# Hybrid transformer: modulation, delta-rule scan, mixers, cross attention, SwiGLU

A Trainium2 kernel in raw Bass, and a series of changes to it. Each change is traced through the code, then its result is given.

Each engine has a Python queue (`Eng`): `do` appends an instruction that increments the engine's semaphore and returns a token, and `wait` puts the waits for the tokens passed to it in front of the next instruction. Weights arrive in blocks of 1024 columns through four raw slots; ScalarE rounds a block to an F32R `hi`, VectorE subtracts to form `lo`, and TensorE adds three products per weight tile in PSUM. PSUM banks, `tmp` tiles and other small tiles rotate through `Ring` objects whose slots' `free` lists hold the tokens of the last users. SBUF tiles lie at fixed word offsets that later phases reuse, and `border = P.all()` collects the marks of the four compute engines so that a new phase can wait for the old one. `block1` runs modulation, two norms and, for each `hg`, projections by `chunk` and a delta-rule scan.

## The inputs

The reference program's inputs, by name, type and shape:

~~~text
x: float32 [1, 512, 1024]
c: float32 [1, 1024]
ctx: float32 [1, 256, 1024]
c_ctx: float32 [1024]
norm1_g: float32 [1, 1024]
norm2_g: float32 [1, 1024]
w_mod: float32 [1, 1024, 6144]
b_mod: float32 [1, 6144]
ffn_w_in: float32 [1, 1024, 5632]
ffn_conv_w: float32 [1, 3, 2816]
ffn_conv_b: float32 [1, 2816]
ffn_w_out: float32 [1, 2816, 1024]
gdn_w_in: float32 [1, 1024, 4128]
gdn_conv_w: float32 [1, 5, 3072]
gdn_a_log: float32 [1, 2, 8]
gdn_dt_bias: float32 [1, 2, 8]
gdn_norm_g: float32 [1, 128]
gdn_w_out: float32 [1, 1024, 1024]
mlstm_w_in: float32 [0, 1024, 3104]
mlstm_gate_b: float32 [0, 2, 2, 8]
mlstm_norm_g: float32 [0, 128]
mlstm_w_out: float32 [0, 1024, 1024]
attn_w_in: float32 [0, 1024, 1536]
attn_q_norm_g: float32 [0, 128]
attn_k_norm_g: float32 [0, 128]
attn_w_out: float32 [0, 1024, 1024]
final_norm_g: float32 [1024]
mem_2: float32 [1, 256, 1024]
w_in_2: float32 [2, 1024, 8608]
g_mix_2: float32 [2, 1024]
a_gq_2: float32 [2, 384]
a_gkv_2: float32 [2, 256]
a_wuq_2: float32 [2, 384, 768]
a_wukv_2: float32 [2, 256, 1024]
b_lb_2: float32 [2, 2, 1024]
b_gout_2: float32 [2, 64]
c_sink_2: float32 [2, 8]
rel_bias_2: float32 [32, 8]
w_br_a_2: float32 [2, 512, 1024]
w_br_b_2: float32 [2, 512, 1024]
w_br_c_2: float32 [2, 512, 1024]
w_out_2: float32 [2, 1024, 1024]
g_x_2: float32 [2, 1024]
g_mem_2: float32 [2, 1024]
x_wq_2: float32 [2, 1024, 1024]
x_wkv_2: float32 [2, 1024, 2048]
x_wo_2: float32 [2, 1024, 1024]
g_ffn_2: float32 [2, 1024]
f_w1_2: float32 [2, 1024, 2816]
f_w3_2: float32 [2, 1024, 2816]
f_w2_2: float32 [2, 2816, 1024]
g_final_2: float32 [1024]
~~~

## The kernel

This version passes the check below. Parts that the changes do not touch are left out, as marked.

~~~python
import math
import numpy as np
import concourse.mybir as mybir
F32 = mybir.dt.float32
F32R = mybir.dt.float32r
ALU = mybir.AluOpType
ACT = mybir.ActivationFunctionType
AXX = mybir.AxisListType.X
EPS = 1e-6
BL = 1024
NRAW = 4
NHI = 3
FF = 2816
WIN_COLS = {}
_o = 0
for _n, _w in (("cq", 384), ("ckv", 256), ("kr", 32), ("bq", 1024), ("bff", 1024), ("bfb", 1024), ("bi", 512),
               ("bg", 512), ("q", 512), ("k", 128), ("v", 128), ("ga", 1024), ("gb", 1024), ("gc", 1024)):
    WIN_COLS[_n] = _o
    _o += _w
def const_table():
    i = np.arange(128)
    cols = {}
    parts = []
    def add(name, a):
        cols[name] = (sum(p.shape[1] for p in parts), a.shape[1])
        parts.append(np.ascontiguousarray(a, np.float32))
# ... lines 27 to 51 left out
def level_table():
    i = np.arange(128)
    r, c = i[:, None], i[None, :]
    out = []
    for d in range(2):
        for b in (1, 2, 4, 8, 16, 32, 64):
            pair = (r // (2 * b)) == (c // (2 * b))
            low = pair & ((r // b) % 2 == 1) & ((c // b) % 2 == 0)
            m = low if d == 0 else low.T
            out.append(np.where(m, -1.0, 0.0))
    return np.concatenate(out, 1).astype(np.float32)
# ... lines 63 to 86 left out
def pack_vectors(a):
    cols, n = vec_specs()
    out = np.zeros((128, n), np.float32)
    def put(name, v):
        o, w = cols[name]
        out[:v.shape[0], o:o + w] = v
    def fold(v):
        return np.asarray(v).reshape(-1, 128).T
# ... lines 95 to 111 left out
    for l in range(2):
# ... lines 113 to 115 left out
        put(f"gout{l}", np.tile(np.asarray(a["b_gout_2"][l]), 2)[:, None])
# ... lines 117 to 121 left out
def pack_weights(a, plan, nblk):
    out = np.zeros((nblk, 128, BL), np.float32)
    for blk, off, (name, l, r0, cols), n in plan:
        w = np.asarray(a[name])[l] if l is not None else np.asarray(a[name])
        out[blk, :, off:off + n] = (w[r0:r0 + 128] if isinstance(r0, int) else w[r0])[:, cols]
    return out
class Eng:
    def __init__(self, sem):
        self.sem, self.n, self.q, self.seen = sem, 0, [], {}
    def wait(self, *toks):
        for t in toks:
            if t is None:
                continue
            if isinstance(t, list):
                self.wait(*t)
                continue
            sem, v = t
            key = id(sem)
            if self.seen.get(key, 0) < v:
                self.seen[key] = v
                self.q.append(("w", sem, v))
    def do(self, fn, *toks):
        self.wait(*toks)
        self.n += 1
        self.q.append(["i", fn, True])
        return (self.sem, self.n)
    def quiet(self, fn, *toks):
        self.wait(*toks)
        self.q.append(["i", fn, False])
    def mark(self):
        for it in reversed(self.q):
            if it[0] == "i":
                if not it[2]:
                    it[2] = True
                    self.n += 1
                return (self.sem, self.n)
        return None
    def emit(self, e):
        for it in self.q:
            if it[0] == "w":
                e.wait_ge(it[1], it[2])
            elif it[0] == "d":
                it[1](e).then_inc(it[2], 16)
            else:
                ins = it[1](e)
                if it[2]:
                    ins.then_inc(self.sem, 1)
class Slot:
    def __init__(self, ap):
        self.ap, self.free, self.held = ap, [], False
class Ring:
    def __init__(self, slots):
        self.slots, self.i = slots, 0
    def get(self):
        while True:
            s = self.slots[self.i % len(self.slots)]
            self.i += 1
            if not s.held:
                return s
    def hold(self):
        s = self.get()
        s.held = True
        return s
class Tile:
    pass
def bc4(ap, n=4):
    p, w = ap.shape
    return ap.unsqueeze(1).broadcast_to([p, n, w])
def bcl(ap, w):
    p, n = ap.shape
    return ap.unsqueeze(2).broadcast_to([p, n, w])
class Prog:
    def __init__(self, nc, ctx, d):
        self.nc, self.ctx, self.d = nc, ctx, d
        S = lambda n: ctx.enter_context(nc.semaphore(n))
# ... lines 197 to 199 left out
        self.banks = Ring([Slot(ctx.enter_context(nc.psum_tensor(f"ps{i}", [128, 512], F32))[:, :]) for i in range(8)])
# ... lines 201 to 226 left out
        self.raw = self.sb("wraw", self.RAWO, [128, NRAW, BL])
        self.wlo = self.sb("wlo", self.RAWO, [128, NRAW, BL], F32R)
        self.whi = self.sb("whi", self.HIO, [128, NHI, BL], F32R)
        self.x = self.sb("x", self.X, [128, 8, 512])
# ... lines 231 to 234 left out
    def sb(self, name, off, shape, dt=F32):
        self.nsb += 1
        n = 1
        for s in shape[1:]:
            n *= s
        if hasattr(self, "END"):
            assert off + n <= self.END, (name, off, n, self.END)
        t = self.nc.alloc_sbuf_tensor_at(f"{name}_{self.nsb}", shape, dt, offset=self.base + 4 * off, align_bytes=4)
        return t[tuple(slice(None) for _ in shape)]
    def con(self, name):
        o, w = self.ccols[name]
        return self.CON[:, o:o + w]
    def vec(self, name):
        o, w = self.vcols[name]
        return self.VEC[:, o:o + w]
    def all(self):
        return [self.pe.mark(), self.act.mark(), self.dve.mark(), self.pool.mark()] + self.io
    def a(self, out, in_, func, *toks, bias=0.0, scale=1.0, acc=None):
        if acc is None:
            return self.act.do(lambda e: e.activation(out, in_, func, bias=bias, scale=scale), *toks)
        return self.act.do(lambda e: e.activation(out, in_, func, bias=bias, scale=scale, accum_out=acc), *toks)
    def tt(self, eng, out, a, b, op, *toks):
        return eng.do(lambda e: e.tensor_tensor(out, a, b, op), *toks)
    def ts(self, eng, out, a, s1, op0, *toks, s2=None, op1=None):
        if op1 is None:
            return eng.do(lambda e: e.tensor_scalar(out, a, s1, None, op0), *toks)
        return eng.do(lambda e: e.tensor_scalar(out, a, s1, s2, op0, op1), *toks)
    def stt(self, out, a, s, op0, b, op1, *toks):
        return self.dve.do(lambda e: e.scalar_tensor_tensor(out=out, in0=a, scalar=s, in1=b, op0=op0, op1=op1), *toks)
    def cp(self, eng, out, a, *toks):
        if eng is self.act:
            return self.a(out, a, ACT.Copy, *toks)
        return eng.do(lambda e: e.tensor_copy(out, a), *toks)
    def mm(self, out, lhsT, rhs, start, stop, *toks, skip=False):
        self.pe.quiet(lambda e: e.matmul(out, lhsT, rhs, start=start, stop=stop, skip_group_check=skip), *toks)
    def tr(self, out, in_, *toks):
        k = in_.shape[0]
        idn = self.con("id")[0:k, 0:k]
        self.pe.quiet(lambda e: e.transpose(out, in_, idn), *toks)
    def load(self, out, in_, *toks):
        self.sp.wait(*toks)
        sem = self.ctx.enter_context(self.nc.semaphore(f"s_ld{self.n_ld}"))
        self.n_ld += 1
        self.sp.q.append(("d", lambda e: e.dma_start(out, in_), sem))
        return (sem, 16)
    def store(self, out, in_, *toks):
        self.sp.wait(*toks)
        self.sp.q.append(("d", lambda e: e.dma_start(out, in_), self.s_st))
        self.n_st += 16
        return (self.s_st, self.n_st)
    def _issue(self, b):
        s = b % NRAW
        self.sp.wait(self.pe_done.get(b - NRAW))
        dst = self.raw[:, s, :]
        self.sp.q.append(("d", lambda e: e.dma_start(dst, self.wd[b]), self.wsem[s]))
        self.dmat[b] = (self.wsem[s], 16 * (b // NRAW + 1))
    def _split(self, b):
        hi, raw, lo = self.whi[:, b % NHI, :], self.raw[:, b % NRAW, :], self.wlo[:, b % NRAW, :]
        t = self.a(hi, raw, ACT.Copy, self.dmat[b], self.pe_done.get(b - NHI))
        t2 = self.tt(self.dve, lo, raw, hi.bitcast(F32), ALU.subtract, t, self.dmat[b])
        self.splitt[b] = [t, t2]
    def take(self, key, n):
        if self.off + n > BL:
            if self.blk < 0:
                for b in range(NRAW):
                    self._issue(b)
                self._split(0)
                self._split(1)
                self.blk = 0
            else:
                self.pe_done[self.blk] = self.pe.mark()
                self.blk += 1
                self._issue(self.blk + NRAW - 1)
                self._split(self.blk + 1)
            self.off = 0
        t = Tile()
        t.hi = self.whi[:, self.blk % NHI, self.off:self.off + n]
        t.lo = self.wlo[:, self.blk % NRAW, self.off:self.off + n]
        t.toks = self.splitt[self.blk]
        self.plan.append((self.blk, self.off, key, n))
        self.off += n
        return t
    def proj(self, keys, rhs, *toks, kt=None):
        nk = len(keys)
        for k, key in enumerate(keys):
            w = self.take(key, 128)
            for out, his, los in rhs:
                self.mm(out, w.hi, his[k], k == 0, False, w.toks, *toks, kt and kt[k])
                self.mm(out, w.hi, los[k], False, False)
                self.mm(out, w.lo, his[k], False, k == nk - 1)
        return self.pe.mark()
    def projT(self, keys, n, outs, his, los, *toks, kt=None):
        nk = len(keys)
        for k, key in enumerate(keys):
            w = self.take(key, n)
            for c, (out, first) in enumerate(outs):
                h, l = his[k][:, c * 128:(c + 1) * 128], los[k][:, c * 128:(c + 1) * 128]
                self.mm(out, h, w.hi, k == 0 and first, False, w.toks, *toks, kt and kt[k], skip=True)
                self.mm(out, l, w.hi, False, False, skip=True)
                self.mm(out, h, w.lo, False, k == nk - 1, skip=True)
        return self.pe.mark()
    def rroot(self, out, tmp, src, scale, *toks):
        n = out.shape[1]
        t = self.ts(self.dve, tmp, src, scale, ALU.mult, *toks, s2=EPS, op1=ALU.add)
        return self.tt(self.pool, out, tmp, self.con("mhalf")[:, 0:n], ALU.pow, t), t
    def rms(self, *a, **kw):
        return self.finish(self.rms_steps(*a, **kw))
    def finish(self, g):
        while True:
            try:
                next(g)
            except StopIteration as e:
                return e.value
    def rms_steps(self, xs, T, D, gains, dst, sq, *toks, shifts=None, pre=None, late=None):
        P, nk, nt = self, len(xs), T // 128
        ts = [pre]
        if pre is None:
            ts = []
            for k in range(nk):
                if k % 2 == 0:
                    ts.append(P.a(sq[k], xs[k], ACT.Square, *toks))
                else:
                    ts.append(P.tt(P.dve, sq[k], xs[k], xs[k], ALU.mult, *toks))
            yield
        b = P.banks.get()
        for c in range(nt):
            for k in range(len(ts)):
                P.mm(b.ap[:, c:c + 1], sq[k][:, c * 128:(c + 1) * 128], P.con("ones")[:, 0:1], k == 0, k == len(ts) - 1,
                     ts[k], b.free)
        tp = P.pe.mark()
        sm = P.sml.get()
        r, te = P.rroot(sm.ap[:, 0:nt], sm.ap[:, 8:8 + nt], b.ap[:, 0:nt], 1.0 / D, tp, sm.free)
        b.free = [te]
        yield
        b = P.banks.get()
        for c in range(nt):
            P.mm(b.ap[:, c * 128:(c + 1) * 128], sm.ap[:, c:c + 1].broadcast_to([128, 128]), P.con("id"), True, True,
                 r, b.free)
        tp = P.pe.mark()
        sm.free = [tp]
        outs, last = [None] * nk, None
        vs = {}
        for k in range(nk + 1):
            if k < nk:
                g = gains[:, k:k + 1]
                s = None if dst[0] == "f32" else P.tmp.get()
                v = dst[1][k] if s is None else s.ap[:, 0:T]
                last = P.stt(v, xs[k], g, ALU.mult, b.ap[:, 0:T], ALU.mult, tp, s and s.free, late, *toks)
                vs[k] = s, v, last
                outs[k] = [last]
            if k == 0 or dst[0] == "f32":
                continue
            s, v, tv = vs[k - 1]
            hi, lo = dst[1][k - 1], dst[2][k - 1]
            if shifts is None:
                t1 = P.a(hi, v, ACT.Copy, tv, tp)
                t2 = P.tt(P.dve if k % 2 else P.pool, lo, v, hi.bitcast(F32), ALU.subtract, t1, tv)
            else:
                sh = shifts[:, k - 1:k]
                t1 = P.a(hi, v, ACT.Identity, tv, tp, bias=sh)
                t2 = P.stt(lo, v, sh, ALU.add, hi.bitcast(F32), ALU.subtract, t1, tv)
            s.free = [t1, t2]
            outs[k - 1] = [t1, t2]
        b.free = [last]
        return outs
    def squares(self, border, off=None):
        o = self.WORK if off is None else off
        self.acc = self.sb("acc", o, [128, 512])
        self.accs = Ring([Slot(self.sb("accs", o + 512 + 512 * i, [128, 512])) for i in range(2)])
        self.acct = None
        self.accb = border
    def square(self, j, t):
        P = self
        if j == 0:
            P.acct = P.a(P.acc, P.x[:, j, :], ACT.Square, t, P.accb)
            return
        s = P.accs.get()
        t1 = P.a(s.ap, P.x[:, j, :], ACT.Square, t, s.free, P.accb)
        P.acct = P.tt(P.dve, P.acc, P.acc, s.ap, ALU.add, t1, P.acct)
        s.free = [P.acct]
    def split(self, hi, lo, src, *toks, eng=None):
        t1 = self.a(hi, src, ACT.Copy, *toks)
        t2 = self.tt(eng or self.dve, lo, src, hi.bitcast(F32), ALU.subtract, t1, *toks)
        return [t1, t2]
    def setup(self):
        P, d = self, self.d
        t = [P.load(P.CON, d["consts"]), P.load(P.VEC, d["vecs"]), P.load(P.x, d["xT"])]
        P.lvl = P.sb("lvl", P.BIAS, [128, 14, 128])
        t.append(P.load(P.lvl, d["levels"].rearrange("p (a b) -> p a b", b=128)))
        P.t0 = t
        m = P.MISC
        P.modv = P.sb("modv", m, [128, 48, 2])
        P.gain = P.sb("gain", m + 96, [128, 4, 8])
        P.svec = P.sb("svec", m + 144, [128, 8, 2])
        P.shi = P.sb("shi", m + 160, [128, 8, 2], F32R)
        P.slo = P.sb("slo", m + 176, [128, 8, 2], F32R)
        P.lb = P.sb("lb", m + 192, [128, 2, 2, 2, 8])
        P.lbt = P.sb("lbt", m + 256, [128, 6, 16])
        P.sml = Ring([Slot(P.sb("sml", m + 384 + 64 * i, [128, 64])) for i in range(8)])
        P.ps = P.sb("pst", m + 896, [128, 256])
        for e in (P.pe, P.act, P.dve, P.pool):
            e.wait(t)
    def mod_group(self, g):
        P = self
        b = P.banks.get()
        for k in range(8):
            w = P.take(("w_mod", 0, k * 128, slice(g * 512, g * 512 + 512)), 512)
            P.mm(b.ap[0:2, :], P.shi[:, k, :], w.hi, k == 0, False, w.toks, b.free, P.t_s)
            P.mm(b.ap[0:2, :], P.slo[:, k, :], w.hi, False, False)
            P.mm(b.ap[0:2, :], P.shi[:, k, :], w.lo, False, k == 7)
        row = P.mrow.get()
        t = P.cp(P.act, row.ap, b.ap[0:2, :], P.pe.mark(), row.free)
        b.free = [t]
        yield
        b = P.banks.get()
        for c in range(4):
            P.tr(b.ap[:, 2 * c:2 * c + 2], row.ap[:, c * 128:c * 128 + 128], t, b.free)
        tp = P.pe.mark()
        row.free = [tp]
        t = P.tt(P.dve, P.modv[:, 4 * g:4 * g + 4, :], b.ap[:, 0:8].rearrange("p (c v) -> p c v", v=2),
                 bcl(P.vec("b_mod")[:, 4 * g:4 * g + 4], 2), ALU.add, tp)
        b.free = [t]
        P.t_mod = t
    def block1(self):
        P, d = self, self.d
        W = P.WORK
        P.setup()
        cc = P.VEC[:, P.vcols["c"][0]:P.vcols["c"][0] + 16].rearrange("p (v k) -> p k v", v=2)
        t = P.a(P.svec, cc, ACT.Sigmoid)
        t = P.tt(P.dve, P.svec, P.svec, cc, ALU.mult, t)
        P.t_s = P.split(P.shi, P.slo, P.svec, t)
        HHI = P.sb("hhi", W, [128, 8, 512], F32R)
        HLO = P.sb("hlo", W + 4096, [128, 8, 512], F32R)
        HSQ = P.sb("hsq", W, [128, 8, 512])
        CHI = P.sb("chi", W + 8192, [128, 8, 256], F32R)
        CLO = P.sb("clo", W + 10240, [128, 8, 256], F32R)
        CSQ = P.sb("csq", W + 8192, [128, 8, 256])
        QT = P.sb("qt", W + 12288, [128, 4, 512])
        KT = P.sb("kt", W + 14336, [128, 4, 768])
        KM = P.sb("km", W + 17408, [128, 6, 512])
        VM = P.sb("vm", W + 20480, [128, 6, 512])
        SS = P.sb("ss", W + 23552, [128, 2, 512])
        G = W + 24576
        bar = P.sb("bar", G, [128, 6, 2, 2, 8])
        beta = P.sb("beta", G + 192, [128, 6, 2, 8])
        gg = P.sb("gg", G + 288, [128, 6, 2, 8])
        tmpa = P.sb("tmpa", G + 384, [128, 6, 2, 8])
        tmpb = P.sb("tmpb", G + 480, [128, 6, 2, 8])
        ex = P.sb("ex", G + 576, [128, 3, 6, 2, 8])
        nbe = P.sb("nbe", G + 864, [128, 6, 2, 8])
        ea = P.sb("ea", G + 960, [128, 2, 8])
        U = W + 25600
        P.tmp = Ring([Slot(P.sb("tmp", U + 4096 + 512 * i, [128, 512])) for i in range(4)])
        CT = P.sb("ctxt", U, [128, 8, 256])
        OT = P.sb("ot", P.X, [128, 8, 512])
        tc = P.load(CT, d["ctxT"])
        ks = range(8)
        P.mrow = Ring([Slot(P.sb("mrow", W + 12288 + 512 * i, [2, 512])) for i in range(2)])
        tg = []
        norms = [P.rms_steps([CT[:, k, :] for k in ks], 256, 1024, P.gain[:, 1, :],
                             ("split", [CHI[:, k, :] for k in ks], [CLO[:, k, :] for k in ks]),
                             [CSQ[:, k, :] for k in ks], tc, shifts=P.modv[:, 0:8, 1], late=tg),
                 P.rms_steps([P.x[:, k, :] for k in ks], 512, 1024, P.gain[:, 0, :],
                             ("split", [HHI[:, k, :] for k in ks], [HLO[:, k, :] for k in ks]),
                             [HSQ[:, k, :] for k in ks], shifts=P.modv[:, 0:8, 0], late=tg)]
        old = None
        for j in range(4):
            g = P.mod_group(j)
            next(g)
            if old is not None:
                next(old, None)
            if j < 2:
                next(norms[1 - j])
            else:
                next(norms[3 - j])
            old = g
        next(old, None)
        g1 = P.vec("n1")
        tg += [P.stt(P.gain[:, v, :], P.modv[:, 8:16, v], 1.0, ALU.add, g1, ALU.mult, P.t_mod) for v in range(2)]
        kl, kc = (P.finish(g) for g in norms[::-1])
        lat = ([HHI[:, k, :] for k in ks], [HLO[:, k, :] for k in ks])
        ctx = ([CHI[:, k, :] for k in ks], [CLO[:, k, :] for k in ks])
        th = [kl, kc]
        kt = [kl[k] + kc[k] for k in ks]
        hi6 = lambda n, k: (CHI[:, k, n * 128:n * 128 + 128], CLO[:, k, n * 128:n * 128 + 128]) if n < 2 else (
            HHI[:, k, (n - 2) * 128:(n - 1) * 128], HLO[:, k, (n - 2) * 128:(n - 1) * 128])
        def steps():
            b = P.banks.get()
            for k in ks:
                w = P.take(("gdn_w_in", 0, k * 128, slice(4096, 4128)), 32)
                for n in range(6):
                    h, l = hi6(n, k)
                    o = b.ap[:, n * 32:n * 32 + 32]
                    P.mm(o, h, w.hi, k == 0 and n == 0, False, w.toks, b.free, th, skip=True)
                    P.mm(o, l, w.hi, False, False, skip=True)
                    P.mm(o, h, w.lo, False, k == 7, skip=True)
            t = P.cp(P.dve, bar.rearrange("p a b c d -> p (a b c d)"), b.ap[:, 0:192], P.pe.mark())
            b.free = [t]
            dtb = P.vec("dtb").rearrange("p (a b) -> p a b", a=2)
            alog = P.vec("alog").rearrange("p (a b) -> p a b", a=2)
            te = P.a(ea, alog, ACT.Exp)
            tb, ta = [], []
            for n in range(6):
                tb.append(P.a(beta[:, n], bar[:, n, :, 0, :], ACT.Sigmoid, t))
                ta.append(P.tt(P.dve, tmpa[:, n], bar[:, n, :, 1, :], dtb, ALU.add, t))
            fl = lambda x: x.rearrange("p a b c -> p (a b c)")
            t1 = P.ts(P.dve, fl(tmpb), fl(tmpa), -1.0, ALU.mult, ta)
            t1 = P.tt(P.dve, fl(tmpb), fl(tmpb), fl(tmpa), ALU.min, t1)
            t1 = P.a(fl(tmpb), fl(tmpb), ACT.Exp, t1)
            t1 = P.a(fl(tmpb), fl(tmpb), ACT.Ln, t1, bias=P.con("ones")[:, 0:1])
            t1 = P.stt(fl(tmpa), fl(tmpa), 0.0, ALU.max, fl(tmpb), ALU.add, t1)
            tg = [P.stt(gg[:, n], tmpa[:, n], -1.0, ALU.mult, ea, ALU.mult, t1, te) for n in range(6)]
            b = P.banks.get()
            bv = b.ap[:, 0:288].rearrange("p (k n d h) -> p k n d h", k=3, n=6, d=2)
            for kind in range(3):
                for n in range(6):
                    for dd in range(2):
                        m = (("inc1", "inc0"), ("str0", "str1"), ("ones", "ones"))[kind][dd]
                        P.mm(bv[:, kind, n, dd, :], P.con(m), gg[:, n, dd, :], True, True, tg, b.free)
            t = P.a(ex.rearrange("p k n d h -> p (k n d h)"), b.ap[:, 0:288], ACT.Exp, P.pe.mark())
            b.free = [t]
            return [P.stt(fl(nbe), fl(ex[:, 0]), -1.0, ALU.mult, fl(beta), ALU.mult, t, tb), t]
        def wkey(col):
            return [("gdn_w_in", 0, k * 128, slice(col, col + 128)) for k in ks]
        P.mrow = Ring([Slot(P.sb("mrow", U + 5432 + 512 * i, [2, 512])) for i in range(2)])
        def mods():
            for j in range(4, 12):
                yield from P.mod_group(j)
        mod_steps = mods()
        for hg in range(2):
            border = P.all()
            zb = Ring([Slot(P.sb("zb", U + 776 * i, [128, 776])) for i in range(2)])
            ac = Ring([Slot(P.sb("ac", U + 1552 + 776 * i, [128, 776])) for i in range(2)])
            sg = Ring([Slot(P.sb("sg", U + 3104 + 776 * i, [128, 776])) for i in range(2)])
            for s in zb.slots:
                s.free = [P.pool.do(lambda e, o=s.ap[:, a:a + n]: e.memset(o, 0.0), border)
                          for a, n in ((0, 2), (258, 4), (774, 2))]
            def chunk(kind, i, hg=hg, zb=zb, ac=ac, sg=sg, border=border):
                c = {"q": 0, "k": 8, "v": 16}[kind] + hg * 4 + i
                bl = P.banks.get()
                rhs = [(bl.ap, *lat)]
                if kind != "q":
                    bc = P.banks.get()
                    rhs.append((bc.ap[:, 0:256], *ctx))
                    tp = P.proj(wkey(c * 128), rhs, bl.free, bc.free, kt=kt)
                else:
                    tp = P.proj(wkey(c * 128), rhs, bl.free, kt=kl)
                next(mod_steps, None)
                z = zb.get()
                t1 = P.cp(P.act, z.ap[:, 262:774], bl.ap, tp, z.free)
                bl.free = [t1]
                off, n = 260, 512
                if kind != "q":
                    t1 = P.cp(P.act, z.ap[:, 2:258], bc.ap[:, 0:256], tp)
                    bc.free = [t1]
                    off, n = 0, 772
                a, s = ac.get(), sg.get()
                wv = P.vec("gconv")[:, c * 5:c * 5 + 5]
                t = P.ts(P.dve, a.ap[:, 0:n], z.ap[:, off:off + n], wv[:, 0:1], ALU.mult, t1, a.free, border)
                for j in range(1, 5):
                    t = P.stt(a.ap[:, 0:n], z.ap[:, off + j:off + j + n], wv[:, j:j + 1], ALU.mult, a.ap[:, 0:n],
                              ALU.add, t)
                z.free = [t]
                t = P.a(s.ap[:, 0:n], a.ap[:, 0:n], ACT.Sigmoid, t, s.free, border)
                if kind == "v":
                    tv = P.tt(P.pool, a.ap[:, 0:n], a.ap[:, 0:n], s.ap[:, 0:n], ALU.mult, t)
                    s.free = [tv]
                    yield
                    tr6(VM, i, lambda m: a.ap[:, m * 128:m * 128 + 128] if m < 2 else
                        a.ap[:, 260 + (m - 2) * 128:260 + (m - 1) * 128], [tv, border])
                    a.free = [P.pe.mark()]
                    return
                if kind == "q":
                    dst, nt = QT[:, i, :], 4
                    tm = [P.tt(P.pool, dst, a.ap[:, 0:512], s.ap[:, 0:512], ALU.mult, t, border)]
                else:
                    dst, nt = KT[:, i, :], 6
                    tm = [P.tt(P.pool, dst[:, 0:256], a.ap[:, 0:256], s.ap[:, 0:256], ALU.mult, t, border),
                          P.tt(P.pool, dst[:, 256:768], a.ap[:, 260:772], s.ap[:, 260:772], ALU.mult, t)]
                a.free = tm
                tq = P.a(s.ap[:, 0:nt * 128], dst, ACT.Square, tm)
                yield
                b = P.banks.get()
                for m in range(nt):
# ... lines 619 to 624 left out
                if kind == "q":
                    r = P.ts(P.pool, sm.ap[:, 0:nt], sm.ap[:, 0:nt], 128.0 ** -0.5, ALU.mult, r)
                yield
                last = []
                for m0 in range(0, nt, 4):
                    mm_ = min(4, nt - m0)
                    b = P.banks.get()
                    for m in range(mm_):
                        P.mm(b.ap[:, m * 128:m * 128 + 128], sm.ap[:, m0 + m:m0 + m + 1].broadcast_to([128, 128]),
                             P.con("id"), True, True, r, b.free)
                    v = dst[:, m0 * 128:(m0 + mm_) * 128]
                    t = P.tt(P.dve, v, v, b.ap[:, 0:mm_ * 128], ALU.mult, P.pe.mark(), tq)
                    b.free = [t]
# ... lines 638 to 642 left out
                tr6(KM, i, lambda m: dst[:, m * 128:m * 128 + 128], [last, border])
            def tr6(dst, i, src, toks):
                for m0, mn in ((0, 4), (4, 2)):
                    b = P.banks.get()
                    for m in range(mn):
                        P.tr(b.ap[:, m * 128:m * 128 + 128], src(m0 + m), toks, b.free)
                    t = P.cp(P.act, dst[:, m0:m0 + mn, i * 128:i * 128 + 128],
                             b.ap[:, 0:mn * 128].rearrange("p (a b) -> p a b", b=128), P.pe.mark())
                    b.free = [t]
# ... lines 652 to 663 left out
        YHI = P.sb("yhi", W + 12288, [128, 8, 512], F32R)
        YLO = P.sb("ylo", W + 16384, [128, 8, 512], F32R)
        SQ = P.sb("osq", U, [128, 8, 512])
# ... lines 667 to 713 left out
        FH = P.sb("fh", W, [128, 8, 512], F32R)
        FL = P.sb("fl", W + 4096, [128, 8, 512], F32R)
# ... lines 716 to 720 left out
        GH = P.sb("gh", W + 9728, [128, 11, 512], F32R)
        GL = P.sb("gl", W + 15360, [128, 11, 512], F32R)
# ... lines 723 to 768 left out
    def norm_x(self, gain, pre=True):
        P, W = self, self.WORK
        border = P.all()
        xs = [P.x[:, k, :] for k in range(8)]
        t = P.rms(xs, 512, 1024, P.vec(gain), ("f32", xs), [P.acc], border, pre=P.acct)
        P.squares(border, W + 1536)
        for j in range(8):
            P.square(j, t[j])
    def gdn_scan(self, hg, U, QT, KT, KM, VM, SS, gg, beta, ex, nbe, OT, t_dec):
        P = self
        sl = [[P.sb(f"u{d}{i}", U + (d * 8 + i) * 512, [128, 512]) for i in range(8)] for d in range(2)]
        v4 = lambda ap: ap.rearrange("p (a b) -> p a b", b=128)
        H = lambda ap, h: ap[:, h * 128:h * 128 + 128]
# ... lines 782 to 785 left out
        for s in range(6):
# ... lines 787 to 790 left out
            GU, ED, EQ, PP, AT, XX, YY, PT = ([sl[d][i] for d in range(2)] for i in range(8))
            AA, VV, RR, VN, VD, BV = GU, ED, GU, PP, AT, XX
# ... lines 793 to 865 left out
            for d in range(2):
                n = ns[d]
                S = SS[:, d, :]
# ... lines 869 to 912 left out
    def block2(self):
        P, W = self, self.WORK
        border = P.all()
        OH = P.sb("oh", W + 4096, [128, 512])
        LN = P.sb("ln", W + 4608, [8, 512])
# ... lines 918 to 922 left out
        line = P.nc.dram_tensor("bias_lines", (8, 128, 512), F32, kind="Internal").ap()
# ... lines 924 to 929 left out
        L = [P.lbt[:, i, :].rearrange("p (d h) -> p d h", d=2) for i in range(6)]
# ... lines 931 to 947 left out
    def win(self, l, name, i):
        o = WIN_COLS[name] + i * 128
        return [("w_in_2", l, k * 128, slice(o, o + 128)) for k in range(8)]
    def layer(self, l):
        P, W = self, self.WORK
# ... lines 953 to 957 left out
        Y = {}
# ... lines 959 to 971 left out
    def norm_h(self, gain):
        P, W = self, self.WORK
        border = P.all()
        P.tmp = Ring([Slot(P.sb("tmp", W + 20480 + 512 * i, [128, 512])) for i in range(4)])
        P.kt = P.rms([P.x[:, k, :] for k in range(8)], 512, 1024, P.vec(gain), ("split", *P.h), [P.acc], border, pre=P.acct)
        P.t_h = [x for y in P.kt for x in y]
    def soft_exp(self, p, s, c, scale, sm, tok, *more, extra=None):
        P = self
        mx, ng, su = (sm[:, 8 * i + c:8 * i + c + 1] for i in range(3))
        t = P.dve.do(lambda e: e.reduce_max(mx, s, AXX), tok, *more)
        if extra is not None:
            t = P.ts(P.dve, ng, mx, extra, ALU.max, t, s2=-scale, op1=ALU.mult)
        else:
            t = P.ts(P.dve, ng, mx, -scale, ALU.mult, t)
        return P.a(p, s, ACT.Exp, t, bias=ng, scale=scale, acc=su)
    def soft_norm(self, ps, sm, te, extra=None):
        P, n = self, len(ps)
        ng, su, re = (sm[:, 8 * i:8 * i + n] for i in range(1, 4))
        t = te
        if extra is not None:
            t = P.a(re, ng, ACT.Exp, te, bias=extra)
            t = P.tt(P.dve, su, su, re, ALU.add, t)
        t = P.dve.do(lambda e: e.reciprocal(re, su), t)
        return [P.ts(P.pool if c % 2 else P.dve, ps[c], ps[c], re[:, c:c + 1], ALU.mult, t, te[c]) for c in range(n)]
    def heads(self, gs):
        old = None
        for g in list(gs) + [None]:
            for step in range(2):
                if g is not None:
                    next(g)
                if old is not None:
                    next(old, None)
            old = g
    def mla(self, l, Y):
        P, W = self, self.WORK
        border = P.all()
        M = W + 20480
        CQ = P.sb("cq", M, [128, 3, 512])
        CK = P.sb("ck", M + 1536, [128, 2, 512])
        QH = P.sb("cqh", M + 2560, [128, 3, 512], F32R)
        QL = P.sb("cql", M + 4096, [128, 3, 512], F32R)
        KH = P.sb("ckh", M + 5632, [128, 2, 512], F32R)
        KL = P.sb("ckl", M + 6656, [128, 2, 512], F32R)
        Q = P.sb("q", M + 7680, [128, 8, 512])
        KR = P.sb("kr", M + 11776, [128, 512])
        P.tmp = Ring([Slot(P.sb("tmp", M + 12288 + 512 * i, [128, 512])) for i in range(2)])
        KK = P.sb("kk", W + 12288, [128, 8, 512])
        V = P.sb("v", W + 16384, [128, 4, 512])
        rope = P.con("rope")
        def evac(bank, out, tp):
            t = P.cp(P.act, out, bank.ap, tp, border)
            bank.free = [t]
            return t
# ... lines 1025 to 1043 left out
        def roped(out, bank, tp, *toks):
            s = P.tmp.get()
            t1 = P.tt(P.dve, s.ap[64:96, :], bank.ap[96:128, :], rope[96:128, :], ALU.mult, tp, s.free, border)
            t2 = P.tt(P.dve, out, bank.ap[64:96, :], rope[64:96, :], ALU.mult, tp, border, *toks)
            t = P.tt(P.dve, out, out, s.ap[64:96, :], ALU.add, t1, t2)
            s.free = [t]
            return t
# ... lines 1051 to 1121 left out
    def hgrn(self, l, Y):
        P, W = self, self.WORK
        border = P.all()
        M = W + 16384
        O = P.sb("ob", W + 12288, [128, 4, 512])
        VT = P.sb("vt", M, [128, 4, 512])
        VX = P.sb("vx", M + 2048, [128, 4, 64, 8])
# ... lines 1129 to 1155 left out
        def spread(h):
            return [P.tt(P.pool, VX[:, c], bcl(VT[:, c, h * 64:h * 64 + 64], 8), bc4(P.con("blk"), 64), ALU.mult,
                         tv, xf[0]) for c in range(4)]
# ... lines 1159 to 1171 left out
        def gates(i):
            u, b, tp = units[i], units[i].b, units[i].tp
            A, B = u.ab.ap
            u.ta = P.a(A, b.ap, ACT.Sigmoid, tp, u.ab.free, border)
            u.tb = P.a(B, b.ap, ACT.Sigmoid, tp, scale=-1.0)
            b.free = [u.ta, u.tb]
        def logs(i):
            u, (h, dd) = units[i], divmod(i, 2)
            A, C = u.ab.ap[0], u.cd.ap[0]
            lb, ml = P.lb[:, 0, l, dd, h:h + 1], P.lb[:, 1, l, dd, h:h + 1]
            t = P.ts(P.dve, A, A, ml, ALU.mult, u.ta, P.t_lb, s2=lb, op1=ALU.add)
            t1 = P.ts(P.dve, C, A, 1e-30, ALU.max, t, u.cd.free, border, s2=C2, op1=ALU.mult)
            t1 = P.ts(P.dve, C, C, 1.0, ALU.min, t1)
            t = P.ts(P.dve, A, A, 1.0 / C2, ALU.max, t)
            u.tl = [t, t1]
        def lns(i):
            u = units[i]
            A, C = u.ab.ap[0], u.cd.ap[0]
            u.tl = [P.a(C, C, ACT.Ln, u.tl), P.a(A, A, ACT.Ln, u.tl)]
# ... lines 1191 to 1210 left out
        def keys(i):
            u, (h, dd) = units[i], divmod(i, 2)
            B, ml = u.ab.ap[1], P.lb[:, 1, l, dd, h:h + 1]
            u.tki = P.stt(u.e.ap, B, ml, ALU.mult, u.e.ap, ALU.mult, u.te, u.tb)
            u.tke = P.stt(u.f.ap, B, ml, ALU.mult, u.f.ap, ALU.mult, u.tf, u.tb)
# ... lines 1216 to 1251 left out
        def running(i):
            u = units[i]
            v, r, tu = u.u.ap, u.r, u.tu
            u.ts = P.dve.do(lambda e: e.tensor_tensor_scan(v[:, r], d0.ap[:, r], v[:, r], 0.0, ALU.mult, ALU.add), tu)
            d0.free = [u.ts]
        def outputs(i):
            u, (h, dd) = units[i], divmod(i, 2)
            A, B = u.ab.ap
# ... lines 1260 to 1280 left out
        def gate(i):
            b = P.banks.get()
            tp = P.proj(P.win(l, "bg", i), [(b.ap, *P.h)], b.free, kt=P.kt)
            t = P.a(G4[:, i, :], b.ap, ACT.Sigmoid, tp, units[12 + i // 2].ab.free)
            t = P.tt(P.dve, G4[:, i, :], b.ap, G4[:, i, :], ALU.mult, t)
            b.free = [t]
            tg.append(t)
# ... lines 1288 to 1317 left out
        SQ = P.sb("hsq", M, [128, 4, 512])
# ... lines 1319 to 1343 left out
    def window(self, l, Y):
        P, W = self, self.WORK
        border = P.all()
        M = W + 20480
        Q = P.sb("wq", M, [128, 4, 512])
        K = P.sb("wk", M + 2048, [128, 512])
        V = P.sb("wv", M + 2560, [128, 4, 128])
# ... lines 1351 to 1421 left out
    def merge(self, l, Y):
        P, W = self, self.WORK
        border = P.all()
        M = W + 20480
        MH = P.sb("mh", M, [128, 8, 512], F32R)
        ML = P.sb("ml", M + 4096, [128, 8, 512], F32R)
# ... lines 1428 to 1454 left out
    def out(self, l, name, YH, YL, ty, nk=8, r0=0, last=True):
        P = self
        P.squares(P.pe.mark())
        for j in ks8:
            b = P.banks.get()
            tp = P.proj([(name, l, (r0 + k) * 128, slice(j * 128, j * 128 + 128)) for k in range(nk)],
                        [(b.ap, [YH[:, k, :] for k in range(nk)], [YL[:, k, :] for k in range(nk)])], b.free, ty)
            t = P.tt(P.dve, P.x[:, j, :], P.x[:, j, :], b.ap, ALU.add, tp, P.t_h)
            b.free = [t]
            if last:
                P.square(j, t)
    def cross(self, l):
        P, W = self, self.WORK
        border = P.all()
        B = W + 8192
        Q = P.sb("xq", B, [128, 8, 512])
        MH = P.sb("xmh", B + 4096, [128, 8, 256], F32R)
        ML = P.sb("xml", B + 6144, [128, 8, 256], F32R)
        K = P.sb("xk", B + 8192, [128, 8, 256])
        V = P.sb("xv", B + 10240, [128, 2, 1024])
        OH = P.sb("xoh", B + 12288, [128, 8, 512], F32R)
        OL = P.sb("xol", B + 16384, [128, 8, 512], F32R)
        R = B + 20480
        MF = P.sb("xmf", R, [128, 8, 256])
        MS = P.sb("xms", R + 2048, [128, 8, 256])
# ... lines 1480 to 1513 left out
        def head(h):
            p, sm = pr.get(), P.sml.get()
            te = []
            for c in range(4):
# ... lines 1518 to 1522 left out
                b.free = [te[c]]
            yield
            tps = P.soft_norm([p.ap[:, c, :] for c in range(4)], sm.ap, te)
            sm.free = tps
            yield
            q = qr.get()
            tt_ = []
            for m in range(2):
                b = P.banks.get()
                for c in range(4):
                    P.tr(b.ap[:, c * 128:c * 128 + 128], p.ap[:, c, m * 128:m * 128 + 128], tps, b.free)
                t = P.cp(P.act if m else P.dve, q.ap[:, m, :], b.ap, P.pe.mark(), q.free, tn)
                b.free = [t]
                tt_.append(t)
            p.free = [P.pe.mark()]
            yield
            for v in range(2):
                b = P.banks.get()
                for m in range(2):
                    o = h * 256 + v * 128
                    P.mm(b.ap, V[:, m, o:o + 128], q.ap[:, m, :], m == 0, m == 1, tt_, tv, b.free)
                t = P.split(OH[:, 2 * h + v, :], OL[:, 2 * h + v, :], b.ap, P.pe.mark(), border)
                b.free = t
# ... lines 1546 to 1549 left out
    def swiglu(self, l):
        P, W = self, self.WORK
        border = P.all()
        GH = P.sb("gh", W + 8192, [128, 11, 512], F32R)
        GL = P.sb("gl", W + 13824, [128, 11, 512], F32R)
# ... lines 1555 to 1557 left out
        for half in range(2):
            tg = []
            wfree = P.all()
            for f in range(11):
# ... lines 1562 to 1573 left out
                t2 = P.split(GH[:, f, :], GL[:, f, :], v.ap, t, wfree, eng=P.pool)
                v.free = t2
                tg += t2
            P.out(l, "f_w2_2", GH, GL, tg, 11, half * 11, half == 1)
ks8 = range(8)
def build(nc, ctx, d, stop=None):
    P = Prog(nc, ctx, d)
    if stop == 3:
        P.setup()
        P.squares(None)
        for j in range(8):
            P.square(j, None)
    else:
        P.block1()
    if stop != 1:
        try:
            P.block2()
        except StopIteration:
            pass
    P.store(d["out"], P.x, P.all())
    P.sp.wait((P.s_st, P.n_st))
    P.sp.wait([(s, 16 * len([b for b in P.dmat if b % NRAW == i])) for i, s in enumerate(P.wsem)])
    nblk = max(P.dmat) + 1
    P.wd = nc.dram_tensor("weights", (nblk, 128, BL), F32, kind="ExternalInput").ap()
    block = ctx.enter_context(nc.Block())
    block.sync(P.sp.emit)
    block.scalar(P.act.emit)
# ... lines 1601 to 1604 left out
def feat(v):
    v = np.asarray(v)
    return np.ascontiguousarray(v.T.reshape(8, 128, v.shape[0]).transpose(1, 0, 2).reshape(128, -1))
def prepare(nc, ctx, inputs, stop=None):
    arrays = {
        "consts": const_table()[1], "levels": level_table(), "buckets": bucket_table(), "vecs": pack_vectors(inputs),
        "xT": feat(inputs["x"][0]), "ctxT": feat(inputs["ctx"][0]), "memT": feat(inputs["mem_2"][0]),
    }
    d = {n: nc.dram_tensor(n, v.shape, F32, kind="ExternalInput").ap() for n, v in arrays.items()}
    for n, t in (("xT", 512), ("ctxT", 256), ("memT", 256)):
        d[n] = d[n].rearrange("p (k t) -> p k t", t=t)
    d["out"] = nc.dram_tensor("out", (128, 8, 512), F32, kind="ExternalOutput").ap()
    if stop == 4:
        d["halt"], stop = True, 3
    plan, nblk = build(nc, ctx, d, stop)
    arrays["weights"] = pack_weights(inputs, plan, nblk)
    return arrays
def kernel(**inputs):
    from contextlib import ExitStack
    import concourse.bacc as bacc
    from concourse.bass_utils import run_bass_kernel_spmd
    nc = bacc.Bacc("TRN2", target_bir_lowering=False, num_devices=1)
    with ExitStack() as ctx:
        arrays = prepare(nc, ctx, inputs)
    r = run_bass_kernel_spmd(nc, [arrays], core_ids=[0])
    out = r.results[0]["out"]
    return np.ascontiguousarray(out.transpose(2, 1, 0).reshape(1, 512, 1024))
~~~

## The check

Each version is built for the chip and then run in the instruction-level simulator with its race detector on. The run must end, and the outputs must be finite and agree with the reference within bounds. A version can fail by a data race (a PSUM bank conflict among them), a semaphore race, a deadlock, NaN or inf, wrong values, a read of memory that it has not written, or a refusal by the build. The simulator fills memory that was never written with NaN and refuses most reads of bytes that still belong to an earlier tile.

## Change 1, to the kernel above

~~~diff
--- before.py
+++ after.py
@@ -560,7 +560,9 @@
         def mods():
             for j in range(4, 12):
                 yield from P.mod_group(j)
+                yield
         mod_steps = mods()
+        ready = th
         for hg in range(2):
             border = P.all()
             zb = Ring([Slot(P.sb("zb", U + 776 * i, [128, 776])) for i in range(2)])
~~~

The change adds a bare `yield` after each `mod_group` in `mods()`, so each group takes two calls of `next(mod_steps, None)`, and assigns an unused `ready`. Two things are to be checked: whether every `mrow` write at `U + 5432` is ordered after all accesses by `gdn_scan` to the `u` tiles on those bytes, and whether all eight groups are issued before their parts of `modv` are read.

`mods` covers `range(4, 12)`, eight groups, and `mod_group` yields once. Without the new line, the call that ends a group also starts the next, so nine calls drain it; with it each group takes two, sixteen in all. `chunk` makes one call, and kinds q, k, v with four values of `i` give 12 calls per `hg`. Pass 0 stops after group 9, so group 10 starts in pass 1, after the first scan.

Group 10 takes `mrow` slot 0, words U+5432 to U+5944; the scan's `u13` spans U+5632 to U+6144, so 312 words are shared. The write `t = P.cp(P.act, row.ap, b.ap[0:2, :], P.pe.mark(), row.free)` names only PE tokens. `border` holds Pool's mark, but `mod_group` never receives it, and ScalarE's wait on `z.free`, the memsets behind `border`, comes after this call.

For `modv`, the 24 calls exceed sixteen, so all groups are issued; `ready` is only a name. ScalarE can nevertheless overwrite `u13` while another engine's last access to it in the scan is still open.

Verdict: it fails with a data race.

Result: the version failed with a data race.

~~~text
RaceCondition: Single-core race (core 0)
WRITE(mrow_51_99) without proper synchronization with prior op READ(u13_70_118) which is Pool instruction #119, but this WRITE is only synchronized with Pool instructions through #118.
Prior Instruction I-6157 :  PL TensorTensor wait:S[s_act]>=212 out=[dt.float32@u14_71_119_set:[[512, 128], [1, 512]]] in=[dt.float32@u13_70_118_set:[[512, 128], [1, 512]], dt.float32@ex_40_88_set+136:[[288, 128], [1, 4], [0, 128]]] op=AluOpType.mult  update:S[s_pool]++1
Current Instruction I-2060 : ACT Activation wait:S[s_pe]>=427 out=[dt.float32@mrow_51_99_set:[[512, 2], [1, 512]]] in=[dt.float32@ps3_set:[[512, 2], [1, 512]], 0, 1, 0] func=ActivationFunctionType.Copy  update:S[s_act]++1
~~~

## Change 2, to the kernel above

~~~diff
--- before.py
+++ after.py
@@ -372,29 +372,26 @@
                  r, b.free)
         tp = P.pe.mark()
         sm.free = [tp]
-        outs, last = [None] * nk, None
-        vs = {}
-        for k in range(nk + 1):
-            if k < nk:
-                g = gains[:, k:k + 1]
-                s = None if dst[0] == "f32" else P.tmp.get()
-                v = dst[1][k] if s is None else s.ap[:, 0:T]
-                last = P.stt(v, xs[k], g, ALU.mult, b.ap[:, 0:T], ALU.mult, tp, s and s.free, late, *toks)
-                vs[k] = s, v, last
-                outs[k] = [last]
-            if k == 0 or dst[0] == "f32":
+        outs, last = [], None
+        for k in range(nk):
+            g = gains[:, k:k + 1]
+            if dst[0] == "f32":
+                last = P.stt(dst[1][k], xs[k], g, ALU.mult, b.ap[:, 0:T], ALU.mult, tp, *toks)
+                outs.append([last])
                 continue
-            s, v, tv = vs[k - 1]
-            hi, lo = dst[1][k - 1], dst[2][k - 1]
+            s = P.tmp.get()
+            v = s.ap[:, 0:T]
+            last = P.stt(v, xs[k], g, ALU.mult, b.ap[:, 0:T], ALU.mult, tp, s.free, late, *toks)
+            hi, lo = dst[1][k], dst[2][k]
             if shifts is None:
-                t1 = P.a(hi, v, ACT.Copy, tv, tp)
-                t2 = P.tt(P.dve if k % 2 else P.pool, lo, v, hi.bitcast(F32), ALU.subtract, t1, tv)
+                t1 = P.a(hi, v, ACT.Copy, last, tp)
+                t2 = P.tt(P.pool if k % 2 else P.dve, lo, v, hi.bitcast(F32), ALU.subtract, t1, last)
             else:
-                sh = shifts[:, k - 1:k]
-                t1 = P.a(hi, v, ACT.Identity, tv, tp, bias=sh)
-                t2 = P.stt(lo, v, sh, ALU.add, hi.bitcast(F32), ALU.subtract, t1, tv)
+                sh = shifts[:, k:k + 1]
+                t1 = P.a(hi, v, ACT.Identity, last, tp, bias=sh)
+                t2 = P.stt(lo, v, sh, ALU.add, hi.bitcast(F32), ALU.subtract, t1, last)
             s.free = [t1, t2]
-            outs[k - 1] = [t1, t2]
+            outs.append([t1, t2])
         b.free = [last]
         return outs
     def squares(self, border, off=None):
~~~

The change unrolls the one-step skew in `rms_steps`, so each `k` issues its scaling and its `hi`/`lo` split together, and gives the `f32` case its own branch without `late`. Two things are to be checked: whether no caller of the `f32` branch depends on `late`, and whether each `P.tmp` slot stays intact until both `hi` and `lo` have been made from it.

The printed uses of `late` are the two `late=tg` in `block1`, both with a `"split"` destination, and that branch still passes `late` to its `P.stt`. The printed `"f32"` caller, `norm_x`, passes `border` and `pre=P.acct`, so `late` is `None`, which `Eng.wait` skips. Its `P.stt` keeps `tp` and `*toks`, so its waits are unchanged.

The printed `tmp` rings have four slots, or two in `mla`. The `P.stt` that writes `v` waits for `s.free`. ScalarE's `hi` waits for `last`, and `lo` waits for `t1` and `last`, also when it runs on VectorE itself. Then `s.free = [t1, t2]` names both readers of `v`, and the slot's next writer waits for both.

Without `shifts`, even `k` still subtracts on VectorE and odd `k` on Pool, since the old test saw `k` one higher. Every token belongs to an instruction issued earlier, so no circle of waits forms. `b.free = [last]` names the final VectorE read of the bank, and `outs` has one list per `k`, as the callers index it.

Verdict: it passes the check.

Result: the version passed the check.

## Change 3, to the kernel above

~~~diff
--- before.py
+++ after.py
@@ -296,8 +296,6 @@
     def take(self, key, n):
         if self.off + n > BL:
             if self.blk < 0:
-                for b in range(NRAW):
-                    self._issue(b)
                 self._split(0)
                 self._split(1)
                 self.blk = 0
@@ -416,12 +414,13 @@
         t1 = self.a(hi, src, ACT.Copy, *toks)
         t2 = self.tt(eng or self.dve, lo, src, hi.bitcast(F32), ALU.subtract, t1, *toks)
         return [t1, t2]
-    def setup(self):
+    def setup(self, ct=None):
         P, d = self, self.d
-        t = [P.load(P.CON, d["consts"]), P.load(P.VEC, d["vecs"]), P.load(P.x, d["xT"])]
         P.lvl = P.sb("lvl", P.BIAS, [128, 14, 128])
-        t.append(P.load(P.lvl, d["levels"].rearrange("p (a b) -> p a b", b=128)))
-        P.t0 = t
+        t = [P.load(P.VEC, d["vecs"])]
+        for b in range(NRAW):
+            P._issue(b)
+        t.append(P.load(P.CON, d["consts"]))
         m = P.MISC
         P.modv = P.sb("modv", m, [128, 48, 2])
         P.gain = P.sb("gain", m + 96, [128, 4, 8])
@@ -434,6 +433,10 @@
         P.ps = P.sb("pst", m + 896, [128, 256])
         for e in (P.pe, P.act, P.dve, P.pool):
             e.wait(t)
+        if ct is not None:
+            P.t_ct = P.load(ct, d["ctxT"])
+        P.t_x = P.load(P.x, d["xT"])
+        P.t_lvl = P.load(P.lvl, d["levels"].rearrange("p (a b) -> p a b", b=128))
     def mod_group(self, g):
         P = self
         b = P.banks.get()
@@ -458,7 +461,7 @@
     def block1(self):
         P, d = self, self.d
         W = P.WORK
-        P.setup()
+        P.setup(P.sb("ctxt", W + 25600, [128, 8, 256]))
         cc = P.VEC[:, P.vcols["c"][0]:P.vcols["c"][0] + 16].rearrange("p (v k) -> p k v", v=2)
         t = P.a(P.svec, cc, ACT.Sigmoid)
         t = P.tt(P.dve, P.svec, P.svec, cc, ALU.mult, t)
@@ -487,16 +490,15 @@
         P.tmp = Ring([Slot(P.sb("tmp", U + 4096 + 512 * i, [128, 512])) for i in range(4)])
         CT = P.sb("ctxt", U, [128, 8, 256])
         OT = P.sb("ot", P.X, [128, 8, 512])
-        tc = P.load(CT, d["ctxT"])
         ks = range(8)
         P.mrow = Ring([Slot(P.sb("mrow", W + 12288 + 512 * i, [2, 512])) for i in range(2)])
         tg = []
         norms = [P.rms_steps([CT[:, k, :] for k in ks], 256, 1024, P.gain[:, 1, :],
                              ("split", [CHI[:, k, :] for k in ks], [CLO[:, k, :] for k in ks]),
-                             [CSQ[:, k, :] for k in ks], tc, shifts=P.modv[:, 0:8, 1], late=tg),
+                             [CSQ[:, k, :] for k in ks], P.t_ct, shifts=P.modv[:, 0:8, 1], late=tg),
                  P.rms_steps([P.x[:, k, :] for k in ks], 512, 1024, P.gain[:, 0, :],
                              ("split", [HHI[:, k, :] for k in ks], [HLO[:, k, :] for k in ks]),
-                             [HSQ[:, k, :] for k in ks], shifts=P.modv[:, 0:8, 0], late=tg)]
+                             [HSQ[:, k, :] for k in ks], P.t_x, shifts=P.modv[:, 0:8, 0], late=tg)]
         old = None
         for j in range(4):
             g = P.mod_group(j)
@@ -511,6 +513,8 @@
         next(old, None)
         g1 = P.vec("n1")
         tg += [P.stt(P.gain[:, v, :], P.modv[:, 8:16, v], 1.0, ALU.add, g1, ALU.mult, P.t_mod) for v in range(2)]
+        for e in (P.pe, P.act, P.dve, P.pool):
+            e.wait(P.t_x, P.t_lvl)
         kl, kc = (P.finish(g) for g in norms[::-1])
         lat = ([HHI[:, k, :] for k in ks], [HLO[:, k, :] for k in ks])
         ctx = ([CHI[:, k, :] for k in ks], [CLO[:, k, :] for k in ks])
@@ -519,15 +523,20 @@
         hi6 = lambda n, k: (CHI[:, k, n * 128:n * 128 + 128], CLO[:, k, n * 128:n * 128 + 128]) if n < 2 else (
             HHI[:, k, (n - 2) * 128:(n - 1) * 128], HLO[:, k, (n - 2) * 128:(n - 1) * 128])
         def steps():
-            b = P.banks.get()
+            bl, bc = P.banks.get(), P.banks.get()
             for k in ks:
                 w = P.take(("gdn_w_in", 0, k * 128, slice(4096, 4128)), 32)
-                for n in range(6):
-                    h, l = hi6(n, k)
-                    o = b.ap[:, n * 32:n * 32 + 32]
-                    P.mm(o, h, w.hi, k == 0 and n == 0, False, w.toks, b.free, th, skip=True)
-                    P.mm(o, l, w.hi, False, False, skip=True)
-                    P.mm(o, h, w.lo, False, k == 7, skip=True)
+                for out, (his, los) in ((bl.ap[0:32, :], lat), (bc.ap[0:32, 0:256], ctx)):
+                    P.mm(out, w.hi, his[k], k == 0, False, w.toks, bl.free, bc.free, kt[k])
+                    P.mm(out, w.hi, los[k], False, False)
+                    P.mm(out, w.lo, his[k], False, k == 7)
+            tp = P.pe.mark()
+            row = P.sb("barow", U + 6456, [32, 768])
+            t = [P.cp(P.act, row[:, 0:256], bc.ap[0:32, 0:256], tp), P.cp(P.dve, row[:, 256:768], bl.ap[0:32, :], tp)]
+            bl.free = bc.free = t
+            b = P.banks.get()
+            for n in range(6):
+                P.tr(b.ap[:, n * 32:n * 32 + 32], row[:, n * 128:n * 128 + 128], t, b.free)
             t = P.cp(P.dve, bar.rearrange("p a b c d -> p (a b c d)"), b.ap[:, 0:192], P.pe.mark())
             b.free = [t]
             dtb = P.vec("dtb").rearrange("p (a b) -> p a b", a=2)
@@ -1580,9 +1589,9 @@
     P = Prog(nc, ctx, d)
     if stop == 3:
         P.setup()
-        P.squares(None)
+        P.squares(P.t_lvl)
         for j in range(8):
-            P.square(j, None)
+            P.square(j, [P.t_x, P.t_lvl])
     else:
         P.block1()
     if stop != 1:
~~~

The change reorders the loads in `setup`, which fills a `ctxt` tile allocated for the call while `block1` allocates `CT` again there, and computes `bar` through transposes of `barow`. Two things are to be checked: whether the bytes loaded through the first `ctxt` handle may be read through the later `CT`, and whether `barow` at `U + 6456` overlaps nothing still in use.

Each call of `sb` runs `alloc_sbuf_tensor_at` and returns a new tensor. `P.setup(P.sb("ctxt", W + 25600, [128, 8, 256]))` makes one, and `P.t_ct = P.load(ct, d["ctxT"])` fills it. With `U = W + 25600`, `CT = P.sb("ctxt", U, [128, 8, 256])` makes a second tensor on the same 2048 words per partition. The diff deletes `tc = P.load(CT, d["ctxT"])`, which was the write through `CT`.

`norms[0]` takes its sources from `CT[:, k, :]`. At `j == 1`, `next(norms[1 - j])` reaches `P.a(sq[k], xs[k], ACT.Square, *toks)` with `k` 0, a read through `CT`. `CT` has not been written, and its bytes still belong to the first `ctxt`, which the check refuses. A chip would not be harmed: the address is the same and `P.t_ct` covers the load.

`barow` spans U+6456 to U+7224. It begins where the second `mrow` slot ends and lies above `tmp`, which ends at U+6144, and `sg`, at U+4656, so that place holds. The run stops at the first square taken over `CT`.

Verdict: it reads memory that it has not written, or goes out of bounds.

Result: the version read memory that it had not written, or went out of bounds.

~~~text
RuntimeError: Attempt to read data for sbuf tensor ctxt_48_96 (id: 53) accessed memory that's potentially conflicting with
  - ctxt_7_55 (line 242, 
~~~
